# Retiming the near-segment step of the first HGRN2 head pair, with a query-projection wait in the decay-tree diagonal matmuls

A Trainium2 kernel in raw Bass, reviewed for correctness before it was run.

## The reference

~~~python
import math
import jax, jax.numpy as jnp
from jax import lax
import numpy as np
D_MODEL = 1024
BATCH = 1
SEQ = 512
DEPTH = 1
D_A = 512
HEAD_DIM_A = 128
N_HEADS_A = D_A // HEAD_DIM_A
CHUNK_A = 64
N_HEADS_B = 8
HEAD_DIM_B = 64
D_B = N_HEADS_B * HEAD_DIM_B
IDX_HEADS = 8
IDX_DIM = 64
TOPK_MAX = 256
Q_BLOCK = 128
N_BUCKETS = 32
MAX_DISTANCE = 128
ALPHA = (2 * DEPTH) ** 0.25
BETA = (8 * DEPTH) ** -0.25
LN_EPS = 1e-5
RMS_EPS = 1e-6
SPLITS = [D_A, D_A, D_A, D_A, D_B, D_B, D_B, D_B, IDX_HEADS * IDX_DIM, IDX_DIM, IDX_HEADS, D_MODEL, D_MODEL]
N_IN = sum(SPLITS)
kernel_name = "hgrn2_dsa_gated_hybrid_deepnorm"
def layer_norm(x, g, b):
    xf = x.astype(jnp.float32)
    mu = jnp.mean(xf, axis=-1, keepdims=True)
    var = jnp.mean(jnp.square(xf - mu), axis=-1, keepdims=True)
    return ((xf - mu) * lax.rsqrt(var + LN_EPS) * g.astype(jnp.float32) + b.astype(jnp.float32)).astype(x.dtype)
def t5_bucket(dist):
    max_exact = N_BUCKETS // 2
    d = jnp.maximum(dist, 0)
    df = jnp.maximum(d, 1).astype(jnp.float32)
    large = max_exact + (jnp.log(df / max_exact) / math.log(MAX_DISTANCE / max_exact)
                         * (N_BUCKETS - max_exact)).astype(jnp.int32)
    large = jnp.minimum(large, N_BUCKETS - 1)
    return jnp.where(d < max_exact, d, large)
def hgrn2_mix(q, f_logit, i, lb):
    B, L, _ = q.shape
    nc = L // CHUNK_A
    f32 = jnp.float32
    fl = f_logit.astype(f32)
    lbf = lb.astype(f32)
    log_f = jnp.logaddexp(jnp.log(lbf), jnp.log1p(-lbf) + jax.nn.log_sigmoid(fl))
    k = (1.0 - lbf) * jax.nn.sigmoid(-fl)
    def heads(t):
        return t.astype(f32).reshape(B, nc, CHUNK_A, N_HEADS_A, HEAD_DIM_A).transpose(1, 0, 3, 2, 4)
    qh, kh, vh, gh = heads(q), heads(k), heads(i), heads(log_f)
    bcum = jnp.cumsum(gh, axis=-2)
    causal = jnp.tril(jnp.ones((CHUNK_A, CHUNK_A), dtype=bool))[:, :, None]
    def step(S, inp):
        qc, kc, vc, bc = inp
        o_inter = jnp.einsum('bhtk,bhkv->bhtv', qc * jnp.exp(bc), S)
        diff = bc[:, :, :, None, :] - bc[:, :, None, :, :]
        decay = jnp.where(causal, jnp.exp(jnp.where(causal, diff, 0.0)), 0.0)
        scores = jnp.einsum('bhtk,bhtsk,bhsk->bhts', qc, decay, kc)
        o = o_inter + jnp.einsum('bhts,bhsv->bhtv', scores, vc)
        b_last = bc[:, :, -1:, :]
        S = jnp.exp(b_last[:, :, 0, :, None]) * S + jnp.einsum('bhsk,bhsv->bhkv', kc * jnp.exp(b_last - bc), vc)
        return S, o
    S0 = jnp.zeros((B, N_HEADS_A, HEAD_DIM_A, HEAD_DIM_A), f32)
    _, o = lax.scan(step, S0, (qh, kh, vh, bcum))
    return o.transpose(1, 0, 3, 2, 4).reshape(B, L, N_HEADS_A, HEAD_DIM_A)
def dsa_mix(q, k, v, q_idx, k_idx, w_idx, rel_bias):
    B, L, _ = q.shape
    f32 = jnp.float32
    topk = min(TOPK_MAX, L // 4)
    nb = L // Q_BLOCK
    kh = k.reshape(B, L, N_HEADS_B, HEAD_DIM_B)
    vh = v.reshape(B, L, N_HEADS_B, HEAD_DIM_B)
    kif = k_idx.astype(f32)
    key_pos = jnp.arange(L, dtype=jnp.int32)
    bidx = jnp.arange(B)[:, None, None]
    def to_blocks(t):
        return t.reshape(B, nb, Q_BLOCK, t.shape[-1]).transpose(1, 0, 2, 3)
    def block(args):
        qb, qib, wb, start = args
        qpos = start + jnp.arange(Q_BLOCK, dtype=jnp.int32)
        causal = key_pos[None, :] <= qpos[:, None]
        qi = qib.astype(f32).reshape(B, Q_BLOCK, IDX_HEADS, IDX_DIM)
        dots = jnp.einsum('bthd,bsd->bths', qi, kif) * (IDX_DIM ** -0.5)
        score = jnp.einsum('bth,bths->bts', wb.astype(f32) * (IDX_HEADS ** -0.5), jax.nn.relu(dots))
        score = jnp.where(causal[None], score, -jnp.inf)
        _, idx = lax.top_k(score, topk)
        valid = idx <= qpos[None, :, None]
        ks = kh[bidx, idx]
        vs = vh[bidx, idx]
        qh = qb.reshape(B, Q_BLOCK, N_HEADS_B, HEAD_DIM_B)
        logits = jnp.einsum('bthd,btkhd->bhtk', qh, ks).astype(f32) * (HEAD_DIM_B ** -0.5)
        bias = rel_bias[t5_bucket(qpos[None, :, None] - idx)].astype(f32)
        logits = logits + bias.transpose(0, 3, 1, 2)
        logits = jnp.where(valid[:, None], logits, -jnp.inf)
        p = jax.nn.softmax(logits, axis=-1)
        o = jnp.einsum('bhtk,btkhd->bthd', p.astype(vs.dtype), vs)
        return o.reshape(B, Q_BLOCK, D_B)
    starts = jnp.arange(nb, dtype=jnp.int32) * Q_BLOCK
    o = lax.map(block, (to_blocks(q), to_blocks(q_idx), to_blocks(w_idx), starts))
    return o.transpose(1, 0, 2, 3).reshape(B, L, D_B)
def hybrid_layer(x, w_in, b_in, w_up_a, w_up_b, w_out, lb, norm_a_g, rel_bias, ln_g, ln_b):
    B, L, _ = x.shape
    proj = jnp.einsum('bld,dn->bln', x, w_in) + b_in
    cuts = [int(c) for c in np.cumsum(SPLITS)[:-1]]
    qa, fa, ia, za, qb, kb, vb, zb, qi, ki, wi, ga, gb = jnp.split(proj, cuts, axis=-1)
    oa = hgrn2_mix(qa, fa, ia, lb)
    oa = oa * lax.rsqrt(jnp.mean(jnp.square(oa), axis=-1, keepdims=True) + RMS_EPS)
    oa = oa.reshape(B, L, D_A) * norm_a_g.astype(jnp.float32)
    ua = jnp.einsum('blc,cd->bld', (oa.astype(x.dtype) * jax.nn.silu(za)), w_up_a)
    ob = dsa_mix(qb, kb, vb, qi, ki, wi, rel_bias)
    ub = jnp.einsum('blc,cd->bld', ob * jax.nn.silu(zb), w_up_b)
    merged = jax.nn.sigmoid(ga) * ua + jax.nn.sigmoid(gb) * ub
    y = jnp.einsum('bld,de->ble', merged, w_out)
    return layer_norm(ALPHA * x + y, ln_g, ln_b)
def setup_inputs(seed: int = 0) -> dict:
    key = jax.random.key(seed)
    ks = jax.random.split(key, 12)
    f32 = jnp.float32
    x = jax.random.normal(ks[0], (BATCH, SEQ, D_MODEL), f32)
    w_in = jax.random.normal(ks[1], (DEPTH, D_MODEL, N_IN), f32) * D_MODEL ** -0.5
    b_in = jax.random.normal(ks[2], (DEPTH, N_IN), f32) * 0.02
    w_up_a = jax.random.normal(ks[3], (DEPTH, D_A, D_MODEL), f32) * (D_A ** -0.5) * BETA
    w_up_b = jax.random.normal(ks[4], (DEPTH, D_B, D_MODEL), f32) * (D_B ** -0.5) * BETA
    w_out = jax.random.normal(ks[5], (DEPTH, D_MODEL, D_MODEL), f32) * (D_MODEL ** -0.5) * BETA
    lb_logits = jax.random.normal(ks[6], (DEPTH, D_A), f32) * 0.5
    norm_a_g = 1.0 + 0.02 * jax.random.normal(ks[7], (DEPTH, D_A), f32)
    rel_bias = jax.random.normal(ks[8], (N_BUCKETS, N_HEADS_B), f32) * 0.5
    ln_g = 1.0 + 0.02 * jax.random.normal(ks[9], (DEPTH, D_MODEL), f32)
    ln_b = 0.02 * jax.random.normal(ks[10], (DEPTH, D_MODEL), f32)
    return {"x": x, "w_in": w_in, "b_in": b_in, "w_up_a": w_up_a, "w_up_b": w_up_b, "w_out": w_out,
            "lb_logits": lb_logits, "norm_a_g": norm_a_g, "rel_bias": rel_bias, "ln_g": ln_g, "ln_b": ln_b}
def reference(x, w_in, b_in, w_up_a, w_up_b, w_out, lb_logits, norm_a_g, rel_bias, ln_g, ln_b):
    lbs = jnp.cumsum(jax.nn.softmax(lb_logits.astype(jnp.float32), axis=0), axis=0)
    lbs = lbs - lbs[0:1]
    h = x
    for layer in range(DEPTH):
        h = hybrid_layer(h, w_in[layer], b_in[layer], w_up_a[layer], w_up_b[layer], w_out[layer],
                         lbs[layer], norm_a_g[layer], rel_bias, ln_g[layer], ln_b[layer])
    return h
_drawn_inputs = setup_inputs
def setup_inputs(seed=0):
    import zlib
    import numpy as np
    out = dict(_drawn_inputs(seed))
    spreads = {}
    factors = {'b_in': 8.0,
     'w_up_b': 2.876,
     'norm_a_g': 8.0,
     'rel_bias': 8.0,
     'ln_g': 2.845,
     'ln_b': 2.92}
    for name, (base, spread) in spreads.items():
        noise = np.random.default_rng([zlib.crc32(name.encode()), seed]).standard_normal(out[name].shape)
        drawn = base * np.exp(spread * noise) if base else spread * noise
        out[name] = __import__('jax').numpy.asarray(drawn.astype(out[name].dtype))
    for name, factor in factors.items():
        out[name] = (out[name] * factor).astype(out[name].dtype)
    return out
~~~

## The kernel before

This version passed the check below.

Parts that the change does not touch are left out, as marked.

~~~python
from contextlib import ExitStack
import numpy as np
import concourse.bass as bass
from concourse import mybir
F32 = mybir.dt.float32
F32R = mybir.dt.float32r
I32 = mybir.dt.int32
ALU = mybir.AluOpType
ACT = mybir.ActivationFunctionType
P = 128
D_MODEL, SEQ, DEPTH = 1024, 512, 1
D_A = D_B = 512
HEADS_A, HEADS_B, HEADS_I = 4, 8, 8
TOPK = min(256, SEQ // 4)
BUCKETS, MAX_DISTANCE = 32, 128
ALPHA = (2 * DEPTH) ** 0.25
LN_EPS, RMS_EPS = 1e-5, 1e-6
KT = D_MODEL // P
TB = SEQ // P
UW = 256
QSCALE = 64 ** -0.5
WSCALE = HEADS_I ** -0.5
NEG = -1e30
TAKEN = -3e38
F_FLOOR = -40.0
SEG = 64
NSEG = SEQ // SEG
LEVELS = (64, 32, 16, 8, 4, 2, 1)
UNITS = ["kiwi", "qi0", "qi1", "zb0", "zb1", "za0", "za1", "qb0", "kb0", "vb0", "qb1", "kb1", "vb1",
         "ia0", "ia1", "fa0", "fa1", "qa0", "qa1", "ga0", "ga1", "ga2", "ga3",
         "gb0", "gb1", "up0", "gb2", "up1", "gb3", "up2", "up3"]
NMAIN = len(UNITS)
NOUT = 4
NU = NMAIN + NOUT
COLUMNS = {"qa": 0, "fa": 512, "ia": 1024, "za": 1536, "qb": 2048, "kb": 2560, "vb": 3072, "zb": 3584,
           "qi": 4096, "ki": 4608, "wi": 4672, "ga": 4680, "gb": 5704}
WKI = 64 + HEADS_I
NPROJ = [sum(n != "kiwi" and not n.startswith("up") for n in UNITS[:u]) for u in range(NMAIN + 1)]
DOTS = [(b, h) for b in range(1, TB) for h in range(HEADS_I)]
ITEMS = [(b, 4 * g + h) for g in range(2) for b in range(TB) for h in range(4)]
GROUPS = [(g, b) for g in range(2) for b in range(TB)]
QK0 = len(DOTS)
TREE0 = QK0 + len(ITEMS)
N_CONSTS = 6
T5W = 3 * P
TREE = [("diag", 0), ("diag", 1), ("lv", 0), ("lv", 1), ("128", 0), ("lv", 2),
        ("256", 0), ("lv", 3), ("256", 1), ("lv", 4), ("lv", 5), ("lv", 6)]
NTREE = len(TREE)
Q_DOTS = 4 * 3
Q_ITEM = [39 + 2 * (i // 2) if i < 16 else 55 + 4 * ((i - 16) // 2) // 3 for i in range(len(ITEMS))]
Q_GROUP = [Q_ITEM[4 * n + 3] + 4 for n in range(len(GROUPS))]
Q_PREP = (64, 68)
Q_NEAR = (70, 77)
Q_TREE = (73, 82)
TREE_AT = (0, 0, 1, 1, 2, 2, 3, 3, 4, 4, 5, 6)
Q_MERGE = Q_TREE[1] + 10
LO_DVE = (0, 1) + tuple(range(Q_PREP[0] // 4 + 1, Q_MERGE // 4 + 2))
ROUNDS = TOPK // 8
DMA_SCRATCH, CONST_BYTES, ALIGNED = 4096, 128, 6144
FAR_COPIES = [sum(b >= 2 and h % 4 < 2 for b, h in ITEMS[:i + 1]) for i in range(len(ITEMS))]
def topk_rounds():
    plan = {}
    for b, first, per in ((1, 18, 1.8), (2, 27, 1.8), (3, 36, 1.8)):
        for r in range(ROUNDS):
            plan.setdefault(first + int(r / per), []).append((b, r))
    return plan
def hybrid_kernel(nc, x_t, x_tok, w_units, w_kiwi, b_cols, b_ia, b_vb, lb_cols, g_cols, rel_bias,
                  ln_g, ln_b, one_hot, ident, causal, tree_masks, out):
    with ExitStack() as ctx:
        def sb(name, shape, dt=F32, stack=ctx):
            return stack.enter_context(nc.sbuf_tensor(name, shape, dt))
        def sem(name):
            return ctx.enter_context(nc.semaphore(name))
        sb("align", [P, (ALIGNED - DMA_SCRATCH - CONST_BYTES) // 4])
        x_hi, x_lo = (sb(n, [P, KT, SEQ], F32R) for n in ("x_hi", "x_lo"))
        w_raw = sb("w_raw", [P, 2, KT * UW])
        w_hi, w_lo = (sb(n, [P, 2, KT, UW], F32R) for n in ("w_hi", "w_lo"))
        z_a = sb("z_a", [P, HEADS_A, SEQ])
        z_b = sb("z_b", [P, HEADS_B // 2, SEQ])
        U1 = 78 * 1024 + 512
        with ExitStack() as s:
            k_hi2, k_lo2 = sb("k_hi2", [P, SEQ], F32R, s), sb("k_lo2", [P, SEQ], F32R, s)
            with ExitStack() as s2:
                q_hl = sb("q_hl", [P, HEADS_I, SEQ], F32R, s2)
            q_b, k_b = sb("q_b", [P, 4, SEQ], stack=s), sb("k_b", [P, 4, SEQ], stack=s)
            score = {b: sb(f"score{b}", [P, (b + 1) * P], stack=s) for b in range(1, TB)}
            wi_t = score[TB - 1][64:WKI, :]
            relus = sb("relus", [P, 2, SEQ], stack=s)
            v_b = sb("v_b", [P, TB, D_B], stack=s)
            with ExitStack() as s2:
                kiwi_raw = sb("kiwi_raw", [P, KT, WKI], stack=s2)
                kiwi_hi, kiwi_lo = (sb(n, [P, KT, WKI], F32R, s2) for n in ("kiwi_hi", "kiwi_lo"))
            t5 = sb("t5", [P, HEADS_B, 2 * P], stack=s)
            t5_turned = sb("t5_turned", [P, HEADS_B, 2 * P], stack=s)
            pen = {b: sb(f"pen{b}", [P, (b + 1) * P], stack=s) for b in range(1, TB)}
            logit = sb("logit", [P, 2, SEQ], stack=s)
            prob = sb("prob", [P, 4, SEQ], stack=s)
            prob_t = sb("prob_t", [P, 4, SEQ], stack=s)
        with ExitStack() as s:
            cum = sb("cum", [P, HEADS_A, SEQ], stack=s)
            q_a = sb("q_a", [P, HEADS_A, SEQ], stack=s)
            k_a = sb("k_a", [P, HEADS_A, SEQ], stack=s)
            reset = sb("reset", [P, SEQ], stack=s)
            far_f = sb("far_f", [P, 4, 2, 4], stack=s)
            far_g = sb("far_g", [P, 2, NSEG], stack=s)
            sb("to_v_b", [P, 640 - 48], stack=s)
            q_c = sb("q_c", [P, 2, 2, SEQ // 2], stack=s)
            square = sb("square", [P, 2, SEQ], stack=s)
            q_r, k_l = sb("q_r", [P, 2, SEQ], stack=s), sb("k_l", [P, 2, SEQ], stack=s)
            dec = sb("dec", [P, 2, 2 * SEQ], stack=s)
            with ExitStack() as s2:
                dec_1, log_1 = (sb(n, [P, 2, 2 * SEQ], stack=s2) for n in ("dec_1", "log_1"))
            att = sb("att", [P, 2, TB, SEQ], stack=s)
            far = sb("far", [P, 4, 2, SEQ // 2], stack=s)
        with ExitStack() as s:
            o_hi, o_lo = (sb(n, [P, 8, SEQ], F32R, s) for n in ("o_hi", "o_lo"))
            m_hi, m_lo = (sb(n, [P, KT, SEQ], F32R, s) for n in ("m_hi", "m_lo"))
            g_b = sb("g_b", [P, 4, SEQ], stack=s)
            mix = sb("mix", [P, 2, SEQ], stack=s)
        with ExitStack() as s:
            y_sb = sb("y_sb", [P, TB, D_MODEL], stack=s)
        sb("over", [P, U1 // 4])
        with ExitStack() as s:
            v_a = sb("v_a", [P, TB, D_A], stack=s)
            gate_a = sb("gate_a", [P, KT, SEQ], stack=s)
        with ExitStack() as s:
            hot_sb, table = sb("hot_sb", [BUCKETS, T5W], stack=s), sb("table", [HEADS_B, T5W], stack=s)
            rel_sb = sb("rel_sb", [BUCKETS, HEADS_B], stack=s)
            sb("under", [P, 2048 - 2 * T5W - HEADS_B], stack=s)
            x_raw = sb("x_raw", [P, KT, SEQ], stack=s)
        with ExitStack() as s:
            ln_gb = sb("ln_gb", [P, 2, D_MODEL], stack=s)
            x_res = sb("x_res", [P, TB, D_MODEL], stack=s)
        sb("over_2", [P, 6 * 1024])
        k_c = sb("k_c", [P, 2, 2 * SEQ])
        id_sb = sb("id_sb", [P, P])
        causal_sb = sb("causal_sb", [P, P])
        ones_sb = sb("ones_sb", [P, P])
        masks_sb = sb("masks_sb", [P, len(LEVELS) - 2, 64], I32)
        bias = sb("bias", [P, 2 * NMAIN])
        bias_q = sb("bias_q", [P, 2 * NMAIN])
        bias_ia, bias_vb = sb("bias_ia", [P, D_A]), sb("bias_vb", [P, D_B])
        w_idx = sb("w_idx", [P, TB, HEADS_I])
        lb = sb("lb", [P, 7, HEADS_A])
        g_a = sb("g_a", [P, HEADS_A])
        eps = sb("eps", [P, 2])
        best8 = sb("best8", [P, 8])
        nmax = sb("nmax", [P, 4])
        prob_sum, prob_rcp = sb("prob_sum", [P, 4]), sb("prob_rcp", [P, 4])
        stats, aggr, rstd = sb("stats", [P, TB, 2, 6]), sb("aggr", [P, TB, 2]), sb("rstd", [P, TB, 2])
        ps = [ctx.enter_context(nc.psum_tensor(f"bank{i}", [P, 512], F32)) for i in range(8)]
        proj_bank, log_bank, turn_bank, out_bank = ps[0:2], ps[2:4], ps[4:6], ps[6:8]
        kiwi_bank = out_bank[0]
        up_bank = log_bank + turn_bank
        y_bank = [out_bank + proj_bank, log_bank + turn_bank]
        t5_row = nc.dram_tensor("t5_row", [HEADS_B, T5W], F32).ap()
        x_in = [sem(f"x_in{k}") for k in range(KT)]
        w_in = [[sem(f"w_in{j}_{a}") for a in range(2)] for j in range(2)]
        early_in = sem("early_in")
        k_hi_done, q_hi_done, wi_done, kiwi_out, k_twice = (
            sem(n) for n in ("k_hi_done", "q_hi_done", "wi_done", "kiwi_out", "k_twice"))
        kiwi_in, wi_turned = sem("kiwi_in"), sem("wi_turned")
        consts_in, table_in, row_out, t5_in = sem("consts_in"), sem("table_in"), sem("row_out"), sem("t5_in")
        t5_done, logit_far = sem("t5_done"), sem("logit_far")
        ln_in = sem("ln_in")
        res_in = [sem(f"res_in{t}") for t in range(TB)]
        y_out = sem("y_out")
        table_full, table_done = sem("table_full"), sem("table_done")
        pool_set, bias_q_done = sem("pool_set"), sem("bias_q_done")
        lb_step, lb_exp, lb_log, dve_step = (sem(n) for n in ("lb_step", "lb_exp", "lb_log", "dve_step"))
        x_hi_done, x_lo_done = sem("x_hi_done"), sem("x_lo_done")
        hi_done, lo_done, lo_dve = sem("hi_done"), sem("lo_done"), sem("lo_dve")
        part_done = sem("part_done")
        proj_out = [sem(f"proj_out{j}") for j in range(2)]
        log_full, log_out = sem("log_full"), [sem(f"log_out{j}") for j in range(2)]
        turn_full, turn_out = sem("turn_full"), [sem(f"turn_out{j}") for j in range(2)]
        pv_done, recur_done = sem("pv_done"), sem("recur_done")
        out_out = [sem(f"out_out{j}") for j in range(2)]
        up_out = [sem(f"up_out{j}") for j in range(4)]
        w_idx_done, relu_used, pen_done = sem("w_idx_done"), sem("relu_used"), sem("pen_done")
        logit_pre, exp_done, rcp_done, norm_done = (sem(n) for n in ("logit_pre", "exp_done", "rcp_done", "norm_done"))
        z_sig, gate_a_done = sem("z_sig"), sem("gate_a_done")
        f_dve, f_act, cum_done, k_done = (sem(n) for n in ("forget_dve", "forget_act", "cum_done", "k_done"))
        seg_decay, rl_done, near_done = sem("seg_decay"), sem("rl_done"), sem("near_done")
        reset_set, far_done = sem("reset_set"), sem("far_done")
        dist_end, dist_pool, dist_dve = sem("dist_end"), sem("dist_pool"), sem("dist_dve")
        fac_done, qk_done = sem("fac_done"), sem("qk_done")
        sq_done, rms_done, branch_a = (sem(n) for n in ("sq_done", "rms_done", "branch_a"))
        o_hi_done, o_lo_done = sem("o_hi_done"), sem("o_lo_done")
        mix_done, m_hi_done, m_lo_done = (sem(n) for n in ("mix_done", "m_hi_done", "m_lo_done"))
        y_full, y_aggr = sem("y_full"), sem("y_aggr")
        ln_log, ln_rstd, y_done = sem("ln_log"), sem("ln_rstd"), sem("y_done")
        rounds = topk_rounds()
        def unit_width(u):
            return WKI if u < NMAIN and UNITS[u] == "kiwi" else UW
        def raw(u):
            return kiwi_raw if u == 0 else w_raw[:, u % 2, :].rearrange("p (k n) -> p k n", k=KT)
        def split_target(u, kiwi, over_x, ring):
            if u == 0:
                return kiwi
            if NMAIN <= u < NMAIN + 2:
                c = (u - NMAIN) * UW
                return over_x[:, :, c:c + UW]
            return ring[:, u % 2, :, :]
        def wait_split_target(eng, u):
            gb3, up2, up3 = (UNITS.index(n) for n in ("gb3", "up2", "up3"))
            last = {NMAIN: gb3, NMAIN + 1: gb3, NMAIN + 2: up2, NMAIN + 3: up3}.get(u, u - 2)
            if last >= 1:
                eng.wait_ge(part_done, parts(last, 1))
        def parts(u, i):
            return 2 * u + i if u else 1
        def wait_lo(eng, u, n):
            if u in LO_DVE:
                eng.wait_ge(lo_dve, 4 * LO_DVE.index(u) + n)
            else:
                eng.wait_ge(lo_done, 4 * (u - sum(d < u for d in LO_DVE)) + n)
        def wait_proj_out(eng, name, i):
            eng.wait_ge(proj_out[i], NPROJ[UNITS.index(name)] + 1)
# ... lines 219 to 285 left out
                for a in range(2):
                    load_half(u, a)
                if u == 3:
                    sp.wait_ge(table_done, 1)
                    sp.dma_start(t5_row, table[:]).then_inc(row_out, 16)
                if u == 5:
                    sp.wait_ge(row_out, 16)
                    slid = bass.AP(t5_row.tensor, t5_row.offset, [[1, P], [T5W, HEADS_B], [1, 2 * P]])
                    sp.dma_start(t5_turned[:], slid).then_inc(t5_in, 16)
            sp.wait_ge(recur_done, HEADS_A)
            sp.dma_start(ln_gb[:, 0, :], ln_g.partition_broadcast(P)).then_inc(ln_in, 16)
            sp.dma_start(ln_gb[:, 1, :], ln_b.partition_broadcast(P)).then_inc(ln_in, 16)
            sp.wait_ge(mix_done, KT)
            for t in range(TB):
                sp.dma_start(x_res[:, t, :], x_tok[t]).then_inc(res_in[t], 16)
            for t in range(TB):
                for half in range(2):
                    c = slice(half * 512, half * 512 + 512)
                    sp.wait_ge(y_done, 2 * t + half + 1)
                    sp.dma_start(out[t][:, c], y_sb[:, t, c]).then_inc(y_out, 16)
            sp.wait_ge(y_out, 16 * 2 * TB)
        @block.tensor
        def _(pe):
            def split_product(dst, a_hi, a_lo, b_hi, b_lo, first, last):
                nc.tensor.matmul(dst, a_hi, b_hi, start=first, stop=False)
                nc.tensor.matmul(dst, a_hi, b_lo, start=False, stop=False)
                return nc.tensor.matmul(dst, a_lo, b_hi, start=False, stop=last)
            def wait_piece(u, k):
                if k % 2 == 0:
                    wait_lo(pe, u, k // 2 + 1)
                if u == 0:
                    pe.wait_ge(x_lo_done, k + 1)
            def wait_bank(u, i):
                if NPROJ[u]:
                    pe.wait_ge(proj_out[i], NPROJ[u])
            def quarter_f(u, i, j):
                if j == 0:
                    wait_bank(u, i)
                c = slice(i * P, i * P + P)
                for k in range(4 * j, 4 * j + 4):
                    if i == 0:
                        wait_piece(u, k)
                    mm = split_product(proj_bank[i][:], w_hi[:, u % 2, k, c], w_lo[:, u % 2, k, c],
                                       x_hi[:, k, :], x_lo[:, k, :], k == 0, k == KT - 1)
                if j == 1:
                    mm.then_inc(part_done, 1)
            def opening():
                def kiwi(k):
                    wait_piece(0, k)
                    return split_product(kiwi_bank[0:WKI, :], kiwi_hi[:, k, :], kiwi_lo[:, k, :],
                                         x_hi[:, k, :], x_lo[:, k, :], k == 0, k == KT - 1)
                def first_qi(i, k):
                    wait_piece(1, k)
                    c = slice(i * P, i * P + P)
                    return split_product(proj_bank[i][:], w_hi[:, 1, k, c], w_lo[:, 1, k, c],
                                         x_hi[:, k, :], x_lo[:, k, :], k == 0, k == KT - 1)
                for k in range(3):
                    kiwi(k)
                for k in range(KT // 2):
                    if k == 2:
                        kiwi(3)
                    first_qi(0, k)
                    first_qi(1, k)
                for k in range(KT // 2, KT):
                    done = kiwi(k)
                    if k < KT - 1:
                        first_qi(0, k)
                done.then_inc(part_done, 1)
                first_qi(0, KT - 1).then_inc(part_done, 1)
                for k in range(KT // 2, KT):
                    done = first_qi(1, k)
                done.then_inc(part_done, 1)
            def quarter_t(u, i, j):
                if j == 0:
                    wait_bank(u, i)
                tk = queries(2 * i + j)
                for k in range(KT):
                    if i == 0 and j == 0:
                        wait_piece(u, k)
                    mm = split_product(proj_bank[i][:, j * UW:(j + 1) * UW], x_hi[:, k, tk], x_lo[:, k, tk],
                                       w_hi[:, u % 2, k, :], w_lo[:, u % 2, k, :], k == 0, k == KT - 1)
                if j == 1:
                    mm.then_inc(part_done, 1)
            def turn_wi():
                pe.wait_ge(wi_done, 1)
                pe.wait_ge(early_in, 32)
                for t in range(TB):
                    mm = nc.tensor.transpose(turn_bank[0][:, t * HEADS_I:(t + 1) * HEADS_I], wi_t[:, queries(t)],
                                             id_sb[64:WKI, 64:WKI])
                mm.then_inc(wi_turned, 1)
            def quarter_up(u, i, j):
                fill = 2 * (2 * int(UNITS[u][2]) + i) + j
                if fill < 2:
                    wait_log_out(pe, TREE0 + 2 * NTREE - 2 + fill)
                    pe.wait_ge(o_hi_done, 2 * (j + 1))
                    pe.wait_ge(o_lo_done, 2 * (j + 1))
                elif fill < 4:
                    wait_turn_out(pe, len(ITEMS) + HEADS_A - 4 + fill)
                else:
                    pe.wait_ge(up_out[fill % 4], fill // 4)
                c = slice(i * P, i * P + P)
                for k in range(4 * j, 4 * j + 4):
                    if i == 0:
                        wait_piece(u, k)
                    mm = split_product(up_bank[fill % 4][:], w_hi[:, u % 2, k, c], w_lo[:, u % 2, k, c],
                                       o_hi[:, k, :], o_lo[:, k, :], k % 4 == 0, k % 4 == 3)
                if j == 1:
                    mm.then_inc(part_done, 1)
            def log_slot(idx):
                if idx >= 2:
                    wait_log_out(pe, idx - 2)
                return log_bank[idx % 2]
            def dots(i):
                b, h = DOTS[i]
                dst = log_slot(i)
                if i == 0:
                    for name in ("qi0", "qi1"):
                        wait_proj_out(pe, name, 0)
                        wait_proj_out(pe, name, 1)
                    pe.wait_ge(k_twice, 2)
                n = (b + 1) * P
                nc.tensor.matmul(dst[:, 0:n], q_hl[:, h, queries(b)], k_hi2[:, 0:n], start=True, stop=False)
                nc.tensor.matmul(dst[:, 0:n], q_hl[:, h, queries(b)], k_lo2[:, 0:n],
                                 start=False, stop=True).then_inc(log_full, 1)
            def scores(i):
                b, h = ITEMS[i]
                dst = log_slot(QK0 + i)
                if b == 0 and h % 2 == 0:
                    wait_proj_out(pe, f"qb{h // 4}", h // 2 % 2)
                    wait_proj_out(pe, f"kb{h // 4}", h // 2 % 2)
                n = (b + 1) * P
                nc.tensor.matmul(dst[:, 0:n], q_b[rows(h), h // 2, queries(b)], k_b[rows(h), h // 2, 0:n],
                                 start=True, stop=True).then_inc(log_full, 1)
            def turn_probs(i):
                b, h = ITEMS[i]
                pe.wait_ge(norm_done, i + 1)
                if i >= 2:
                    wait_turn_out(pe, i - 2)
                for c in range(b + 1):
                    mm = nc.tensor.transpose(turn_bank[i % 2][:, queries(c)], prob[:, i % 4, queries(c)], id_sb[:])
                mm.then_inc(turn_full, 1)
            def attend(i):
                b, h = ITEMS[i]
                n = i // 4
                wait_turn_out(pe, i)
                wait_turn_out(pe, i + 1)
                if b == 0 and h % 4 == 0:
                    wait_proj_out(pe, f"vb{h // 4}", 0)
                    wait_proj_out(pe, f"vb{h // 4}", 1)
                if h % 4 == 0 and n >= 2:
                    pe.wait_ge(out_out[n % 2], n // 2)
                for c in range(b + 1):
                    for e in range(2):
                        mm = nc.tensor.matmul(out_bank[n % 2][rows(e), queries(h % 4 // 2)],
                                              v_b[:, c, (h + e) * 64:(h + e) * 64 + 64],
                                              prob_t[:, (i + e) % 4, queries(c)], start=(c == 0), stop=(c == b),
                                              skip_group_check=True)
                        if c == b:
                            mm.then_inc(pv_done, 1)
            def tree(p, n):
                kind, m = TREE[n]
                idx = TREE0 + NTREE * p + n
                dst = log_slot(idx)
                if kind == "diag":
                    pe.wait_ge(k_done, 2 * (p + 1))
                    for t in range(TB):
                        mm = nc.tensor.matmul(dst[:, queries(t)], k_a[:, 2 * p + m, queries(t)],
                                              q_a[:, 2 * p + m, queries(t)], start=True, stop=True)
                elif kind == "lv":
                    if m == 0:
                        pe.wait_ge(near_done, 2 * p + 2)
                    else:
                        pe.wait_ge(qk_done, 2 * (6 * p + m))
                    for a in range(2):
                        for t in range(TB):
                            c = (a * TB + t) * 64
                            if m == 0:
                                parts = ((k_l[:, a, t * P:t * P + 64], q_r[:, a, t * P + 64:t * P + P], 0, 0),)
                            else:
                                key = k_c[:, (m - 1) % 2, a * SEQ + t * P:a * SEQ + t * P + P]
                                query = q_c[:, (m - 1) % 2, a, t * 64:t * 64 + 64]
                                parts = ((key, query, 0, 0),)
                                if m == 1:
                                    parts = ((key[:, 0:32], query[:, 0:32], 0, 0),
                                             (key[:, 64:96], query[:, 32:64], 64, 32))
                            for keys, later, row, col in parts:
                                mm = nc.tensor.matmul(dst[row:row + keys.shape[-1], c + col:c + col + later.shape[-1]],
                                                      keys, later, start=True, stop=True)
                elif kind == "128":
                    pe.wait_ge(far_done, 6 * p + 4)
                    for a in range(2):
                        for t in range(2):
                            mm = nc.tensor.matmul(dst[:, queries(2 * a + t)], far[:, 0, a, queries(t)],
                                                  far[:, 1, a, queries(t)], start=True, stop=True)
                else:
                    pe.wait_ge(far_done, 6 * p + 6)
                    for t in range(2):
                        mm = nc.tensor.matmul(dst[:, t * 256:t * 256 + 256], far[:, 2, m, queries(t)],
                                              far[:, 3, m, :], start=True, stop=True)
                mm.then_inc(log_full, 1)
            def recur(h):
                bank = out_bank[h % 2]
                pe.wait_ge(out_out[h % 2], len(GROUPS) // 2 + h // 2)
                wait_tree_out(pe, h // 2)
                if h == 0:
                    wait_proj_out(pe, "ia1", 0)
                    wait_proj_out(pe, "ia1", 1)
                for s in range(TB):
                    mm = nc.tensor.matmul(bank[:, s * P:SEQ], v_a[:, s, queries(h)], att[:, h % 2, s, s * P:SEQ],
                                          start=(s == 0), stop=(s == TB - 1), skip_group_check=True)
                mm.then_inc(recur_done, 1)
            def mean_square(h):
                i = len(ITEMS) + h
                pe.wait_ge(sq_done, h + 1)
                wait_turn_out(pe, i - 2)
                nc.tensor.matmul(turn_bank[i % 2][:], ones_sb[:], square[:, h % 2, :], start=True,
                                 stop=True).then_inc(turn_full, 1)
            def side(q):
                if q == 8:
                    turn_wi()
                for i in range(2 * (q - Q_DOTS), 2 * (q - Q_DOTS) + 2):
                    if 0 <= i < len(DOTS):
                        dots(i)
                for i in items_at(q - 3)[::2]:
                    attend(i)
                for i in items_at(q - 2):
                    turn_probs(i)
                for i in items_at(q):
                    scores(i)
                for p, n in tree_at(q):
                    tree(p, n)
                for h in range(HEADS_A):
                    if q == Q_TREE[h // 2] + 8:
                        recur(h)
                    if q == Q_TREE[h // 2] + 9:
                        mean_square(h)
            def t5_table():
                pe.wait_ge(table_in, 32)
                pe.wait_ge(w_idx_done, 1)
                nc.tensor.matmul(turn_bank[0][0:HEADS_B, 0:T5W], rel_sb[:], hot_sb[:], start=True,
                                 stop=True).then_inc(table_full, 1)
            opening()
            for u, name in list(enumerate(UNITS))[2:]:
                for q in range(4):
                    i, j = q // 2, q % 2
                    if name.startswith("up"):
                        quarter_up(u, i, j)
                    elif name[:2] in ("vb", "ia"):
                        quarter_t(u, i, j)
                    else:
                        quarter_f(u, i, j)
                    if (u, q) == (2, 1):
                        t5_table()
                        pe.wait_ge(pool_set, 1)
                    side(4 * u + q)
            for half in range(2):
                wait_lo(pe, NMAIN + 2 * half + 1, 4)
                for t in range(TB):
                    bank = y_bank[half][t]
                    if half == 0 and t < 2:
                        pe.wait_ge(out_out[t], len(GROUPS) // 2 + 2)
                    elif half == 0:
                        pe.wait_ge(proj_out[t - 2], NPROJ[NMAIN])
                    else:
                        pe.wait_ge(up_out[t], 2 * KT // 4)
                    for k in range(KT):
                        if half == 0 and t == 0:
                            pe.wait_ge(m_lo_done, k + 1)
                        m = m_hi[:, k, queries(t)], m_lo[:, k, queries(t)]
                        if half == 0:
                            mm = split_product(bank[:], *m, x_hi[:, k, :], x_lo[:, k, :], k == 0, k == KT - 1)
                        else:
                            mm = split_product(bank[:].rearrange("p (s n) -> p s n", s=2), *m,
                                               w_hi[:, :, k, :], w_lo[:, :, k, :], k == 0, k == KT - 1)
                    mm.then_inc(y_full, 1)
        @block.scalar
        def _(act):
            def round_tiles(u, k):
                nc.scalar.activation(split_target(u, kiwi_hi, x_hi, w_hi)[:, k, :], raw(u)[:, k, :],
                                     ACT.Copy).then_inc(hi_done, 1)
            def split_hi(u, a):
                if u == 0:
                    act.wait_ge(kiwi_in, 16)
                else:
                    act.wait_ge(w_in[u % 2][a], 16 * (u // 2 + u % 2))
                if a == 0:
                    wait_split_target(act, u)
                round_tiles(u, slice(4 * a, 4 * a + 4))
            def round_x(k):
                act.wait_ge(x_in[k], 16)
                nc.scalar.activation(x_hi[:, k, :], x_raw[:, k, :], ACT.Copy).then_inc(x_hi_done, 1)
            def leave_bank(u, i):
                name = UNITS[u]
                kind = name[:2]
                if kind in ("vb", "ia", "up") or (name == "kiwi" and i == 1):
                    return
                act.wait_ge(part_done, parts(u, i))
                tile = 0 if name == "kiwi" else 2 * int(name[2]) + i
                c = 2 * u + i
                func, b_col, scale = ACT.Identity, bias[:, c:c + 1], 1.0
                if kind == "ki":
                    nc.scalar.activation(k_hi2[0:64, :], kiwi_bank[0:64, :], ACT.Identity,
                                         bias=bias[0:64, c:c + 1]).then_inc(k_hi_done, 1)
                    nc.scalar.activation(wi_t, kiwi_bank[64:WKI, :], ACT.Identity,
                                         bias=bias[64:WKI, c:c + 1]).then_inc(wi_done, 1)
                    return
                elif kind == "qi":
                    for h in (2 * tile, 2 * tile + 1):
                        nc.scalar.activation(q_hl[rows(h), h, :], proj_bank[i][rows(h), :], ACT.Identity,
                                             bias=bias[rows(h), c:c + 1]).then_inc(q_hi_done, 1)
                    return
                elif kind == "qb":
                    dst, b_col, scale = q_b[:, tile, :], bias_q[:, c:c + 1], QSCALE
                    act.wait_ge(bias_q_done, 1)
                elif kind == "kb":
                    dst = k_b[:, tile, :]
                elif kind in ("zb", "za"):
                    n = 2 * (u - UNITS.index("zb0")) + i
                    if n == 0:
                        act.wait_ge(x_lo_done, KT)
                    nc.scalar.activation(gate_a[:, n, :], proj_bank[i][:], ACT.Sigmoid, bias=b_col).then_inc(z_sig, 1)
                    return
                elif kind in ("fa", "qa"):
                    dst = (cum if kind == "fa" else q_a)[:, tile, :]
                    if name == "fa0" and i == 0:
                        act.wait_ge(pen_done, TB - 1)
                elif kind == "ga":
                    dst = gate_a[:, tile, :]
                    if tile == 0:
                        wait_proj_out(act, "za1", 0)
                        wait_proj_out(act, "za1", 1)
# ... lines 617 to 732 left out
            def side(q):
# ... lines 734 to 740 left out
                for p in range(2):
# ... lines 742 to 748 left out
                    if at == 2:
                        forget(p, 4)
                    if q == Q_NEAR[p] - 1:
                        near_factors(p)
                for p in range(2):
# ... lines 754 to 831 left out
        def _(dve):
# ... lines 833 to 982 left out
            def near_products(p):
                dve.wait_ge(rl_done, 2 * p + 2)
                dve.wait_ge(k_done, 2 * (p + 1))
                wait_proj_out(dve, f"qa{p}", 0)
                wait_proj_out(dve, f"qa{p}", 1)
                nc.vector.tensor_tensor(q_r[:], q_r[:], q_a[:, 2 * p:2 * p + 2, :], ALU.mult).then_inc(near_done, 1)
                nc.vector.tensor_tensor(k_l[:], k_l[:], k_a[:, 2 * p:2 * p + 2, :], ALU.mult).then_inc(near_done, 1)
# ... lines 990 to 1105 left out
            def side(q):
# ... lines 1107 to 1129 left out
                for p in range(2):
                    if q in (Q_PREP[p], Q_PREP[p] + 1, Q_PREP[p] + 2):
                        forget(p, q - Q_PREP[p])
                    if q == Q_NEAR[p]:
                        near_products(p)
                    if q == Q_NEAR[p] + 1:
                        far_factors(p)
                for p in range(2):
# ... lines 1138 to 1214 left out
        def _(pool):
# ... lines 1216 to 1263 left out
            def side(q):
# ... lines 1265 to 1277 left out
                for p in range(2):
                    if q == Q_NEAR[p] - 1:
                        end_distance(p)
                    at = q - Q_TREE[p]
# ... lines 1282 to 1305 left out
def kernel(**inputs):
# ... lines 1307 to 1340 left out
    args = [nc.dram_tensor(f"in_{k}", v.shape, mybir.dt.from_np(v.dtype), kind="ExternalInput").ap()
            for k, v in arrays.items()]
    out = nc.dram_tensor("out_0", (TB, P, D_MODEL), F32, kind="ExternalOutput").ap()
# ... lines 1344 to 1347 left out
~~~

## The change

The near-segment work of head pair 0 (Pool end distances, ScalarE factors, VectorE products, then the far factors) moves two quarter-steps later. VectorE therefore no longer parks at step 70 waiting for a `qa0` projection that TensorE only finishes at step 71. The diagonal score matmuls of the decay tree read `q_a` directly, so they now wait for the projection tile they use. That makes their order explicit instead of inherited from VectorE's earlier position.

~~~diff
--- before.py
+++ after.py
@@ -49,9 +49,9 @@
 Q_DOTS = 4 * 3
 Q_ITEM = [39 + 2 * (i // 2) if i < 16 else 55 + 4 * ((i - 16) // 2) // 3 for i in range(len(ITEMS))]
 Q_GROUP = [Q_ITEM[4 * n + 3] + 4 for n in range(len(GROUPS))]
 Q_PREP = (64, 68)
-Q_NEAR = (70, 77)
+Q_NEAR = (72, 77)
 Q_TREE = (73, 82)
 TREE_AT = (0, 0, 1, 1, 2, 2, 3, 3, 4, 4, 5, 6)
 Q_MERGE = Q_TREE[1] + 10
 LO_DVE = (0, 1) + tuple(range(Q_PREP[0] // 4 + 1, Q_MERGE // 4 + 2))
@@ -447,8 +447,9 @@
                 idx = TREE0 + NTREE * p + n
                 dst = log_slot(idx)
                 if kind == "diag":
                     pe.wait_ge(k_done, 2 * (p + 1))
+                    wait_proj_out(pe, f"qa{p}", m)
                     for t in range(TB):
                         mm = nc.tensor.matmul(dst[:, queries(t)], k_a[:, 2 * p + m, queries(t)],
                                               q_a[:, 2 * p + m, queries(t)], start=True, stop=True)
                 elif kind == "lv":
~~~

## The check

The check is the build for the chip, then a run in the instruction-level simulator with its race detector on. The run must end, and the outputs must be finite and agree with the reference within bounds. The ways it can end:

A. it passes
B. a data race: two accesses to the same memory (SBUF, PSUM or DRAM) that nothing orders, a PSUM bank conflict among them
C. a semaphore race: a wait that different increments can meet, or an increment or clear that is not ordered with a wait and can change what the wait sees
D. deadlock or hang: instructions wait on each other for ever, whether the build finds the cycle, the simulator stops, or the run times out
E. NaN or inf turns up in an output or on the way
F. wrong values: finite, but they differ from the reference by more than the check allows
G. a read of memory that was never written or still holds another tile's data, or an access out of bounds
H. the build refuses the kernel: no space, an operand or instruction that the hardware rules do not allow, or a check of the builder such as low-precision accumulation
I. the chip stops the program with an error

## The review, before the run

**Schedule, with numbers.** `qa0` is unit 17 (steps 68–71) and `qa1` is unit 18 (72–75). Before, `near_factors(0)` and `end_distance(0)` ran at 69, `near_products(0)` at 70 and `far_factors(0)` at 71. Now they run at 71, 71, 72 and 73. The tree of pair 0 starts at 73: both diagonals at 73, `lv 0` and `lv 1` at 74, `128` and `lv 2` at 75, the first `256` at 76. Each consumer still follows its producer in step order.

**q_a into the diagonals (the ordering that moves).** ScalarE writes `q_a[:, tile, :]` with tile = 2p+i. Diagonal m reads `q_a[:, 2 * p + m, ...]`.
- For m=0, TensorE already passed `wait_bank(18, 0)` at step 72, which is `proj_out[0] >= 17`.
- For m=1, `wait_bank(18, 1)` comes only at step 74, after the diagonal at 73.
- The old order probably came through VectorE: `near_products` at 70 waited for both halves of `qa0`, and later `lo_dve` increments for unit 18 carried that to TensorE. Moving the products to 72 can break this chain.
- The new `wait_proj_out(pe, f"qa{p}", m)` asks for `proj_out[m] >= NPROJ[17] + 1 = 17`. That is the right bank, tile and count.
- For p=1 it asks for 18 at step 82, long since met.

**Deadlock from the new wait.** TensorE would stop on the same count at the next quarter anyway. Only diagonal 1 lies between the two stops. The matching `part_done` comes from step 71, and evacuating `qa0` needs nothing from the diagonal. No cycle.

**Deadlock from the move.** `near_products(0)` needs `rl_done >= 2` (ScalarE 71), `k_done >= 2`, and `qa0` (TensorE 71 plus evacuation). TensorE first needs its result at 74, through `near_done >= 2`. VectorE formerly blocked at 70 on the same evacuation, so blocking at 72 is weaker. `far_done >= 4` is needed at 75 and `>= 6` at 76, from VectorE.

**Semaphore counts.** The number and pair order of increments on `near_done`, `rl_done`, `far_done` and `dist_end` do not change. Pair 1 stays at 77, after pair 0. `proj_out[m]` cannot reach 18 before unit 18 has been computed and evacuated, so the new threshold is unambiguous.

**Aliased SBUF.** `q_r` and `k_l` lie over `t5`. `far` lies over the tail of `prob` and over `prob_t`. The last scores are at step 64 and the last `attend` at 67, so writing later only moves away from those readers. At the other end, pair 1 rewrites `q_r` and `k_l` around step 76, while pair 0's `far_factors` now runs at 73 and `lv 0` reads at 74. The margin is smaller, but the order stays far before near.

**Swapped queue order.** `forget(1, 2)` on VectorE and `forget(1, 4)` on ScalarE, both at step 70, now precede pair 0's near work. `forget(0, ...)` always ran before any near work, so the routine likely does not depend on it, though this does not exclude an order that only `forget(1, ...)` inherited.

**PSUM.** `log_slot` and its two-bank rotation are untouched. The order of tree fills is the same.

**Shapes and numerics.** No operand, dtype or formula changes.

**Least trusted place.** This is any tree prelude of pair 0 at offsets −3 and −2 (steps 70 and 71), in the omitted parts of Pool, ScalarE and VectorE.
- Anything there that inherited a `cum_done`, `k_done` or `qa0` wait from the near functions would now run ahead of it.
- On Pool, `end_distance` precedes the tree code within one step, so work at step 71 or later keeps its order.
- On VectorE the near block precedes the second loop within one step, so level products at step 72 or later also follow the `qa0` wait.
- `lv 1` is consumed at 74, so its products most plausibly sit at 72 or 73. Distances need only `cum`.
- A Pool read of `q_a` that relied on the old chain would be a data race. The visible code gives no sign of one.

Chances: A 0.69, B 0.17, C 0.03, D 0.06, E 0.01, F 0.02, G 0.01, H 0.01, I 0.00.

Forecast: A

## The result

The version passed the check. It also gave the right result on a Trainium2 chip.

## An earlier try

An earlier version of this change failed with a data race:

~~~text
RaceCondition: Single-core race (core 0)
READ(q_a) without proper synchronization with prior op WRITE(q_a) which is Activation instruction #200, but this READ is only synchronized with Activation instructions through #190.
Prior Instruction I-3393 : ACT Activation wait:S[part_done]>=35 out=[dt.float32@q_a_set+512:[[2048, 128], [1, 512]]] in=[dt.float32@bank1_set:[[512, 128], [1, 512]], dt.float32@bias_set+35:[[62, 128], [1, 1]], 1, 0] func=ActivationFunctionType.Identity  update:S[proj_out1]++1
Current Instruction I-1797 :  PE Matmult wait:S[k_done]>=2 out=[dt.float32@bank3_set:[[512, 128], [1, 128]]] in=[dt.float32@q_a_set+512:[[2048, 128], [1, 128]], dt.float32@k_a_set+512:[[2048, 128], [1, 128]]] start_tensor_calc=True stop_tensor_calc=True tile_size=(128, 128) tile_position=(0, 0) 
Prior Instruction Traceback:
  File
~~~

From that version to this one:

~~~diff
--- before.py
+++ after.py
@@ -442,18 +442,19 @@
                                               skip_group_check=True)
                         if c == b:
                             mm.then_inc(pv_done, 1)
             def tree(p, n):
                 kind, m = TREE[n]
                 idx = TREE0 + NTREE * p + n
                 dst = log_slot(idx)
                 if kind == "diag":
                     pe.wait_ge(k_done, 2 * (p + 1))
+                    wait_proj_out(pe, f"qa{p}", m)
                     for t in range(TB):
                         mm = nc.tensor.matmul(dst[:, queries(t)], k_a[:, 2 * p + m, queries(t)],
                                               q_a[:, 2 * p + m, queries(t)], start=True, stop=True)
                 elif kind == "lv":
                     if m == 0:
                         pe.wait_ge(near_done, 2 * p + 2)
                     else:
                         pe.wait_ge(qk_done, 2 * (6 * p + m))
                     for a in range(2):
~~~

## Which parts matter

Each of these was run through the same check:

- the change without its part at lines 53 to 53 (from `Q_NEAR = (70, 77)`) of the kernel before: passed the check
- the change without its part at lines 451 to 451 (from `for t in range(TB):`) of the kernel before: failed with a data race ("RaceCondition: Single-core race (core 0) / READ(q_a) without proper synchronization with prior op WRITE(q_a) which is Activation instruction #200, but this READ is only synchronized with Activation instructions through #190. / Prior Instruction I-3393 : ACT Activation wait:S[part_done]>=35 out=[dt.float32@q_a_set+512:[[2048, 128], [1, 512]]] in=[dt.float32@bank1_set:[[512, 128], [1, 512]], dt.float32@bias_set+35:[[62, 128], [1, 1]], 1, 0] func=ActivationFunctionType.Identity  update:S[proj_out1]++1")

## Why

**The four combinations decide the main question.**

| `Q_NEAR[0]` | new wait in `tree` | result |
|---|---|---|
| 70 | no | passed (the kernel before) |
| 70 | yes | passed |
| 72 | no | data race on `q_a` |
| 72 | yes | passed (this version) |

The move alone breaks the kernel. The wait is unnecessary at 70 and necessary at 72.

**Which read raced.**
- The reported matmul reads `q_a_set+512` and `k_a_set+512`, which is tile 1. In `tree` that is `2 * p + m` = 1, so p=0, m=1.
- Its output is `bank3`. The fill index is 24 + 32 + 1 = 57, which is odd, so `log_slot` gives `log_bank[1]` = `ps[3]`.
- The writer reads `bank1` and bias column 35 = 2·17 + 1, so it is half 1 of unit 17, `qa0`. It waits for `part_done` 35 and increments `proj_out1`.

**Why nothing else ordered it.** Both pair 0 diagonals run in `side(73)`.
- For m=0, TensorE has already passed `wait_bank(18, 0)` at step 72, which is `proj_out[0] >= 17`.
- For m=1, the matching `wait_bank(18, 1)` comes at step 74, one step too late.
- `pe.wait_ge(k_done, 2 * (p + 1))` is there for `k_a`; the racing run shows that it did not order this read of `q_a`.

**Why 70 was enough before.** `near_products(0)` waits for both halves of `qa0` on VectorE. `LO_DVE` contains unit 18 at index 3, and `wait_piece(18, k)` at steps 72 and 73 waits for `lo_dve` up to 16. If VectorE issues those splits after the step-70 products, TensorE inherits the `qa0` order. With the products at 72, the splits would come first. The VectorE lines that settle this are left out, so the path is inferred; the runs show only that the order existed at 70 and was lost at 72.

**Why the new wait is exact.** `wait_proj_out(pe, f"qa{p}", m)` waits on `proj_out[m]` for `NPROJ[17] + 1` = 17. The index m matches because evacuation half i writes tile `2 * int(name[2]) + i`. Three slips would break it (not run):
- Index p instead of m would wait on `proj_out[0]` for the m=1 read, a count already met, and the race would stay.
- Dropping the `+ 1` would wait for 16, already met at `wait_bank(17, 1)`.
- Placing the wait after the matmul loop would protect nothing.

For p=1 the wait asks for 18. `wait_bank(19, 0)` and `wait_bank(19, 1)` at steps 76 and 78 already required it before step 82. Only the m=1 wait of pair 0 adds an order at these settings.

**No cycle.** On TensorE, the last increment for `qa0` stands at step 71 and the new wait at step 73. ScalarE's evacuation waits for that earlier increment, so the holder does not stand behind the waiter. TensorE's next quarter would wait for the same 17 anyway.

**The moved work still arrives in time.** `lv 0` at 74 waits `near_done >= 2`, from VectorE step 72. `128` at 75 and `256` from 76 on wait for `far_done` 4 and 6, which VectorE gives (its lines are left out). Increments per pair are unchanged and pair 1 stays at 77.

**Reused bytes.** `q_r` and `k_l` fill exactly the bytes of `t5` (37376 to 45568 from the start of the region). The first `near_factors(1)` is at step 76, after `far_factors(0)` at 73 and `lv 0` at 74 in step order. Its waits are left out; the race detector reported nothing there.

The evidence does not settle whether the retiming makes the kernel faster.

## On a chip

This version gave the right result on a Trainium2 chip, so the pass carried over in that run. One right result does not prove an order: the Trainium skill's page "Trainium Architecture — The Big Picture" says that engines run independent streams synchronised only by semaphores, so an unordered read can still happen to come late enough. The racing variant is not shown to have been run on a chip, and no timing is shown.

## The review in hindsight

The forecast was right. The deciding step separated the two diagonals: "For m=1, `wait_bank(18, 1)` comes only at step 74, after the diagonal at 73." It then checked that the new wait "asks for `proj_out[m] >= NPROJ[17] + 1 = 17`", the right bank, tile and count. The run without the wait raced on exactly that read, tile 1 of `q_a` for pair 0.

The review also named the likely old order, through the `qa0` wait in `near_products` and the `lo_dve` increments for unit 18, and said that moving the products "can break this chain". The runs agree with this, though the VectorE lines that would prove the path are left out.

The largest remaining doubt, 0.17 on a data race, was placed on readers in omitted parts that might have inherited a wait in the same way. That was a fair place for it, since the visible lines could not close it, and the passing run with the race detector on did. There is no real flaw in the argument.

## What to carry to other kernels

When an instruction that carries a wait moves later in one engine's program, look for readers on other engines that got their order from that wait through a later semaphore of the same engine. For each such reader, find its own wait on the producer's semaphore and compare its place in the program with the read, half by half: here one half was covered a step earlier and the other only a step too late. A direct wait at the reader, with the producer's own index and count, does not depend on where another engine's wait stands; when the schedule moves again, check that the producer can still run before that wait and that the count still names it.
